# A change to a kernel

A Trainium2 kernel in raw Bass. Each change is traced through the code before it is run; then its result is given, and at the end why.

## The inputs

From the reference program:

~~~python
D_MODEL = 1024
BATCH = 1
SEQ = 512
DEPTH = 1
DEC_BATCH = 8
DEC_SEQ = 1
PAST_LEN = 4096
PAGE_SIZE = 128
D_MIX = D_MODEL
C_CONV = D_MIX // 2
C_SSM = D_MIX - C_CONV
CONV_WIDTH = 31
SSM_GROUP = 16
SSM_GROUPS = C_SSM // SSM_GROUP
SSM_STATE = 64
PEER_HEADS = 8
N_KEYS = 128
N_EXPERTS = N_KEYS * N_KEYS
PEER_TOPK = 16
D_KEY = 128
PEER_BLOCK = 128
EPS = 1e-6
DT_MIN = 1e-3
DT_MAX = 1e-1
kernel_name = "hybrid_conv_s5_peer_adaln_step"
~~~

The reference program's inputs, by name, type and shape:

~~~text
x_prompt: float32 [1, 512, 1024]
x_sample: float32 [8, 1, 1024]
state_conv: float32 [1, 8, 30, 512]
state_ssm_re: float32 [1, 8, 32, 64]
state_ssm_im: float32 [1, 8, 32, 64]
c_prompt: float32 [1, 1024]
c_sample: float32 [8, 1024]
norm1_g: float32 [1, 1024]
norm2_g: float32 [1, 1024]
w_ada: float32 [1, 1024, 6144]
b_ada: float32 [1, 6144]
w_in: float32 [1, 1024, 1536]
conv_w: float32 [1, 31, 512]
conv_b: float32 [1, 512]
conv_ln_g: float32 [1, 512]
conv_ln_b: float32 [1, 512]
ssm_lambda_re: float32 [1, 32, 64]
ssm_lambda_im: float32 [1, 32, 64]
ssm_log_dt: float32 [1, 32]
ssm_b_re: float32 [1, 32, 64, 16]
ssm_b_im: float32 [1, 32, 64, 16]
ssm_c_re: float32 [1, 32, 16, 64]
ssm_c_im: float32 [1, 32, 16, 64]
ssm_d: float32 [1, 512]
ssm_w_glu: float32 [1, 512, 512]
w_out: float32 [1, 1024, 1024]
peer_w_q: float32 [1, 1024, 1024]
peer_keys: float32 [1, 8, 2, 128, 64]
peer_u: float32 [1, 16384, 1024]
peer_v: float32 [1, 16384, 1024]
final_norm_g: float32 [1024]
w_ada_final: float32 [1024, 2048]
b_ada_final: float32 [2048]
~~~

## The kernel

This version passes the check below. Parts that the changes do not touch are left out, as marked.

~~~python
from contextlib import ExitStack
import concourse.bass as bass
from concourse import mybir
F32 = mybir.dt.float32
F32R = mybir.dt.float32r
U32 = mybir.dt.uint32
I32 = mybir.dt.int32
ALU = mybir.AluOpType
ACT = mybir.ActivationFunctionType
AX = mybir.AxisListType
P = 128
D = 1024
KD = D // P
TP, TS = 512, 8
T = TP + TS
L = 8
NC = TP // L
HALVES = ((0, TP // 2), (TP // 2, T))
CC = 512
CT = CC // P
CW = 31
SG, SQ, SN = 32, 16, 64
ST = SG * SN // P
# ... lines 24 to 27 left out
TILES = ((0, 128), (128, 256), (256, 384), (384, 452), (452, 520))
NTT = len(TILES)
EPS = 1e-6
NRAW = 4
RAW = 1024
# ... lines 33 to 70 left out
def ada(pair, first, last):
    return [("ada", PAIR * pair + KD * c + q) for q in range(first, last) for c in range(2)]
# ... lines 73 to 82 stand in the diff
FSP = {_kind: [STREAM[_n][0] for _n in SPLIT].index(_kind) for _kind in ("in", "out", "q")}
assert NSP % 2 == 0
assert NPRE % NRAW == 0
FIRST = {}
for _n, (_kind, _f) in enumerate(STREAM):
    FIRST.setdefault(_kind, _n)
def after(eng, sem, value):
    if isinstance(value, int) and value <= 0:
        return
    eng.wait_ge(sem, value)
def build(nc, dr, out):
    with ExitStack() as base:
        def sb(stack, name, shape, dt=F32):
            return stack.enter_context(nc.sbuf_tensor(name, shape, dt))
        def sem(name):
            return base.enter_context(nc.semaphore(name))
# ... lines 99 to 101 left out
        ud = nc.dram_tensor("u_shuffle", [SG, SQ, L, NC], F32, kind="Internal").ap()
# ... lines 103 to 109 left out
        ident = sb(base, "ident", [P, P])
# ... lines 111 to 117 left out
        ps = base.enter_context(nc.psum_tensor("ps", [P, 8, 512], F32))
        with ExitStack() as s5:
            with ExitStack() as lo_:
                h1lo = sb(lo_, "h1_lo", [P, KD, T], F32R)
                mixlo = sb(lo_, "mixin_lo", [P, KD, T], F32R)
            h1 = sb(s5, "h1", [P, KD, T])
            mixin = sb(s5, "mixin", [P, KD, T])
            uT = sb(s5, "uT", [P, CT, T])
            FO = sb(s5, "FO", [P, 2, ST, L, SQ])
            with ExitStack() as sp_:
                hlm = sb(sp_, "hlm", [P, 2, 2, RAW], F32R)
                rhi = sb(sp_, "rows_hi", [P, KD, T], F32R)
            ET = sb(s5, "ET", [P, 2, ST, P])
# ... lines 131 to 133 left out
            U = sb(s5, "U", [P, SG, NC + 2 * TS])
# ... lines 135 to 164 left out
        Ysb = ET[0:NC + TS, :, :, :].rearrange("p a t n -> p (a t n)").rearrange(
            "p (t i m) -> p t i m", t=CT, i=L)
        yT = h1[:, 0:CT, :]
# ... lines 168 to 173 left out
        with ExitStack() as tk:
            hl = sb(tk, "hl", [P, 2, 2, RAW], F32R)
# ... lines 176 to 182 left out
            with ExitStack() as tp:
                h2 = sb(tp, "h2", [P, 2, KD, T], F32R)
# ... lines 185 to 226 left out
        s_gw = sem("glu_weights_loaded")
# ... lines 228 to 240 left out
        s_ade = sem("modulation_rows_copied")
        s_adt = sem("modulations_transposed")
        s_mods = sem("modulations_ready")
        s_win = sem("input_projection_ready")
# ... lines 245 to 259 left out
        s_Ve = sem("chunk_inputs_copied")
# ... lines 261 to 265 left out
        s_z = sem("gelu_y_ready")
# ... lines 267 to 273 left out
        s_cpj = sem("conv_partial_sums_joined")
# ... lines 275 to 277 left out
        s_hcm = sem("conv_rows_ready")
        s_h1s = sem("h1_samples_split_hi")
        s_h1l = sem("h1_split_lo")
        s_rh = sem("rows_split_hi")
# ... lines 282 to 286 left out
        s_q = sem("query_product_ready")
        s_qe = sem("queries_copied")
        s_sc = sem("scores_ready")
        s_scd = sem("scores_half_copied")
# ... lines 291 to 334 left out
        def in_bank(w):
            return 2 * ((w + 2) % 3)
# ... lines 337 to 342 stand in the diff
                eng.wait_ge(s_wlo, 2 * n + halves)
            else:
# ... lines 345 to 365 left out
        def natural(rows):
            return rows.rearrange("p (c i) -> p i c", i=L)
# ... lines 368 to 373 left out
        def _(sp):
            def load(n):
                kind, f = STREAM[n]
                if n >= NRAW:
                    sp.wait_ge(*USED[n - NRAW])
                sp.dma_start(raw[:, n % NRAW, :], dr["w_" + kind][f]).then_inc(s_raw[n % NRAW], 16)
            sp.dma_start(par[:], dr["par"]).then_inc(s_par, 16)
            sp.dma_start(cT[:], dr["cT"]).then_inc(s_c, 16)
            for n in range(NRAW):
                load(n)
            for k in range(KD):
                sp.dma_start(x[:, k, :], dr["x"][:, k]).then_inc(s_xl, 16)
            for name, t in (("bm", bm[:]), ("cm", cm[:]), ("bada", bada[:]), ("ngain", ngain[:])):
                sp.dma_start(t, dr[name]).then_inc(s_small, 16)
            for n in range(NRAW, NPRE):
                if n == FIRST["in"] + NRAW:
                    for name, t in (("cw", cw[:]), ("cvec", cvec[:]), ("h0", h0[:])):
# ... lines 391 to 400 stand in the diff
                    sp.dma_start(keys[:], dr["keys"]).then_inc(s_keys, 16)
            for m in range(NRAW):
                sp.wait_ge(*USED[NPRE - NRAW + m])
                sp.dma_start(raw[:, m, :], dr["u"][m]).then_inc(s_raw[m], 16)
            def peer_tile(n):
                sp.dma_start(raw[:, n % NRAW, :], dr["u"][n] if n < NK else dr["v"][n - NK])\
                    .then_inc(s_raw[n % NRAW], 16)
            def v_rows(n):
                b, q = divmod(n, KD)
                dst = vrd.rearrange("(i n) d -> i n d", n=NK)[:, b * JB:(b + 1) * JB, q * P:(q + 1) * P]
                sp.dma_start(dst, dr["v"][n].rearrange("p (j d) -> p j d", d=P)).then_inc(s_vrow, 16)
            def load_gates(b):
                sp.dma_start(GBP[b % 2][:, :, :, :].rearrange("p k j t -> p (k j t)"),
                             gpd[b].rearrange("p k n -> p (k n)")).then_inc(s_gl[b % 2], 16)
            def load_act(j):
                sp.dma_start(hring[:, j % 4, :], hd[j][:, 0:ND]).then_inc(s_hl[j % 4], 16)
            stored = 0
            for m in range(NK):
                sp.wait_ge(s_wlo, 2 * (m + 1))
                peer_tile(m + NRAW)
                sp.wait_ge(s_act, NTT + m + 1)
                sp.dma_start(hd[m], actr[:, m % HR, :]).then_inc(s_hst[m % HR], 16)
                for n in range(9 * m // 8, min(9 * (m + 1) // 8, NK)):
                    v_rows(n)
                while GBLK * (stored + 1) <= tokens_before(m):
                    sp.wait_ge(s_gev, SELC + GPB * (stored + 1))
                    sp.dma_start(gpd[:, :, stored, :].rearrange("b p n -> p b n"),
# ... lines 428 to 430 left out
                if m == PRE:
                    for i in range(HR):
                        sp.wait_ge(s_hst[i], 16 * (m // HR))
                    for i in range(2):
                        sp.wait_ge(s_gst[i], 16 * ((NGS + 1 - i) // 2))
# ... lines 436 to 441 left out
                for j in H_AT.get(m - PRE, ()):
                    sp.wait_ge(s_w, j - 3)
                    load_act(j)
            for i in range(HR):
                sp.wait_ge(s_hst[i], 16 * NK // HR)
            for mm in range(NK):
                n = NK + mm
                if n + NRAW < 2 * NK:
                    lows_ready(sp, n, 2)
                    peer_tile(n + NRAW)
                if mm + 12 < NK:
                    sp.wait_ge(s_w, mm + JB + 1)
                    load_act(mm + 12)
                b = mm // JB
                if mm == 0:
                    sp.wait_ge(s_w, JB)
                    load_gates(2)
                if mm % JB == JB - 1 and b + 3 < NB:
                    sp.wait_ge(s_w, JB * (b + 2))
                    load_gates(b + 3)
            sp.wait_ge(s_hs, 3 * (KD + 1))
            for k in range(KD):
                sp.wait_ge(s_h, 2 * KD + k + 1)
                sp.dma_start(out["y"][:, k], yo[:, k, :]).then_inc(s_out, 16)
            sp.wait_ge(s_out, 16 * KD)
        @block.gpsimd
        def _(pool):
# ... lines 469 to 475 left out
            pool.memset(ident[:], 0.0)
            pool.memset(XR[:, :, L:2 * L - 1, :], 0.0)
            pool.memset(XI[:, :, L:2 * L - 1, :], 0.0)
            pool.memset(Cbd[:], 0.0)
            pool.memset(U[:, :, NC:NC + 2 * TS], 0.0)
# ... lines 481 to 483 left out
            pool.affine_select(out=ident[:], in_=ident[:], compare_op=ALU.not_equal, fill=1.0,
                               base=0, pattern=[[-1, P]], channel_multiplier=1).then_inc(s_const, 1)
            def split_lo(k, ring):
                pool.wait_ge(s_hi, k + 1)
                pool.tensor_tensor(ring[:, k % 2, 1, :], raw[:, SPLIT[k] % NRAW, :], ring[:, k % 2, 0, :].bitcast(F32),
                                   ALU.subtract).then_inc(s_lo, 1)
            def load_chunk_rows(i):
                if i < L:
                    dst, src = U[i * SQ:(i + 1) * SQ, :, 0:NC], ud[:, :, i, :]
                elif i == L:
                    dst, src = U[0:SQ, :, NC:NC + TS], usd
                else:
                    dst, src = U[P - SQ:P, :, NC + TS:NC + 2 * TS], usd
                pool.dma_start(dst, src.rearrange("g q c -> q g c")).then_inc(s_ul, 16)
            for t in range(CT):
                pool.wait_ge(s_uev, t + 1)
                pool.dma_start(ud.rearrange("(t g) q i c -> t (g q) (i c)", t=CT)[t], uT[:, t, 0:TP]).then_inc(s_ush, 16)
                pool.dma_start(usd.rearrange("(t g) q s -> t (g q) s", t=CT)[t], uT[:, t, TP:T]).then_inc(s_ush, 16)
            pool.wait_ge(s_ush, 16 * 2 * CT)
            pool.wait_ge(s_const, 1)
            for i in range(L + 2):
                load_chunk_rows(i)
            pool.wait_ge(s_hc, CT)
# ... lines 507 to 512 stand in the diff
            for k in range(2, KD):
                split_lo(FSP["out"] + k, hlm)
            def low_half(n, half):
                c = slice(512 * half, 512 * half + 512)
                pool.wait_ge(s_whi, 2 * n + half + 1)
                pool.tensor_tensor(hl[:, n % 2, 1, c], raw[:, n % NRAW, c], hl[:, n % 2, 0, c].bitcast(F32),
                                   ALU.subtract).then_inc(s_wlo, 1)
            def gather_acts(g):
                after(pool, s_wd, g - GA + 1)
# ... lines 522 to 526 left out
            def gather_v(g, c):
                tok = g * NGT + c
                if c == 0:
                    after(pool, s_vd, g - VG + 1)
# ... lines 531 to 533 left out
            for k in range(FSP["q"], NSP):
                split_lo(k, hl)
# ... lines 536 to 555 left out
        def _(act):
# ... lines 557 to 561 left out
            def modulation_rows(pair):
                act.wait_ge(s_mod, PAIR * (pair + 1))
                after(act, s_adt, pair)
                act.activation(adaR[:], ps[:, 6, :], ACT.Copy).then_inc(s_ade, 1)
            def split_hi(k, ring):
                n_ = SPLIT[k] if k < NSP else NPRE + k - NSP
                act.wait_ge(s_raw[n_ % NRAW], 16 * (n_ // NRAW + 1))
                act.activation(ring[:, k % 2, 0, :], raw[:, n_ % NRAW, :], ACT.Copy).then_inc(s_hi, 1)
# ... lines 570 to 581 left out
                                   bias=mods[:, first + k, 0:1]).then_inc(s_h, 1)
            act.wait_ge(s_xl, 16 * KD)
# ... lines 584 to 598 stand in the diff
                split_hi(FSP["in"] + t + 2, hlm)
                for h, (a, b) in enumerate(HALVES):
                    last = act.activation(uT[:, t, a:b], ps[:, in_bank(t) + h, 0:b - a], ACT.Copy)
                last.then_inc(s_uev, 1)
            for t in range(CT):
                for w in (CT + 2 * t, CT + 2 * t + 1):
                    act.wait_ge(s_win, w + 1)
                    if w + 2 < 3 * CT:
                        split_hi(FSP["in"] + w + 2, hlm)
                after(act, s_hc, t)
                for h, (a, b) in enumerate(HALVES):
                    last = act.activation(sq[:, 0, a:b], ps[:, in_bank(CT + 2 * t + 1) + h, 0:b - a], ACT.Sigmoid)
                last.then_inc(s_sig, 1)
            for e in range(20):
                if e == 12:
                    act.wait_ge(s_V, 1)
                    for a in range(2):
                        for b in range(3):
                            t0, t1 = 6 * b, min(6 * b + 6, ST)
                            act.activation(V[:, a, t0:t1, :].rearrange("p t c -> p (t c)"),
                                           ps[:, 3 * a + b, 0:(t1 - t0) * (NC + 2 * TS)], ACT.Copy).then_inc(s_Ve, 1)
                    act.wait_ge(s_cp, 1)
                    for i in range(4):
                        act.activation(csum[:, i, :], ps[:, i, :], ACT.Copy).then_inc(s_cpe, 1)
# ... lines 623 to 632 left out
                act.activation(dst, src, ACT.Copy).then_inc(s_prepe, 1)
            act.wait_ge(s_cpj, 1)
            act.activation(cv[:, CP, 0:TP], ps[:, 7, :], ACT.Identity, bias=cvec[:, 0, CP:CP + 1]).then_inc(s_cve, 1)
            modulation_rows(1)
            def chunk_outputs(e):
# ... lines 638 to 652 stand in the diff
                if t:
                    gelu_y(t - 1)
            gelu_y(CT - 1)
            split_hi(FSP["out"], hlm)
            split_hi(FSP["out"] + 1, hlm)
# ... lines 658 to 664 stand in the diff
            act.wait_ge(s_cvd, 1)
            squares("conv", cv, CT)
            root("conv")
            for t in range(CT):
# ... lines 669 to 674 stand in the diff
                    split_hi(FSP["out"] + k + 2, hlm)
                act.wait_ge(s_x1, k + 1)
# ... lines 677 to 679 left out
                if k == 3:
                    modulation_rows(2)
                if k in (5, 6):
                    split_hi(FSP["q"] + k - 5, hl)
            root("rms2")
            act.wait_ge(s_hs, KD + 1 + 1)
            act.activation(h2[:, 0, :, TP:T], h2f[:, :, TP:T], ACT.Copy).then_inc(s_h2s, 1)
            for k in range(KD):
                act.wait_ge(s_hs, KD + 1 + k + 2)
                act.activation(h2[:, 0, k, 0:TP], h2f[:, k, 0:TP], ACT.Identity,
                               bias=mods[:, SH2 + k, 0:1]).then_inc(s_h, 1)
            def peer_hi(n, half):
# ... lines 692 to 696 left out
                act.activation(hl[:, n % 2, 0, c], raw[:, n % NRAW, c], ACT.Copy).then_inc(s_whi, 1)
            for k in range(KD):
                if k == KD - 1:
                    modulation_rows(3)
                act.wait_ge(s_q, k + 1)
                if k + 2 < KD:
                    split_hi(FSP["q"] + k + 2, hl)
                for h, (a, b) in enumerate(HALVES):
                    last = act.activation(qT[:, k, a:b], ps[:, 2 * (k % 2) + h, 0:b - a], ACT.Copy)
                last.then_inc(s_qe, 1)
# ... lines 707 to 709 left out
            for t in range(NTT):
                act.wait_ge(s_sc, t + 1)
                for q in range(2):
                    part, h4 = divmod(q, 2)
                    last = act.activation(sc[0:size(t), t, 8 * h4 + part:8 * h4 + 8:2, :],
                                          ps[0:size(t), 4 * (1 - t % 2) + q, :].rearrange("p (a n) -> p a n", n=NK), ACT.Copy)
# ... lines 716 to 721 left out
            def activation(m):
                act.wait_ge(s_ph, 2 * (m + 1))
                after(act, s_hst[m % HR], 16 * (m // HR))
                for h, (a, b) in enumerate(HALVES):
                    last = act.activation(actr[:, m % HR, a:b], ps[:, 2 * (m % 2) + h, 0:b - a], ACT.Gelu_apprx_tanh)
                last.then_inc(s_act, 1)
# ... lines 728 to 731 left out
            def gate_copy(g):
# ... lines 733 to 736 left out
                act.activation(stage[:, step % 2, :, 4 * i:4 * i + 4].rearrange("p j t -> p t j"),
                               ps[:, 4 + g % 2, :].rearrange("p (t j) -> p t j", t=4), ACT.Copy).then_inc(s_gev, 1)
            def weighted_hi(j):
# ... lines 740 to 742 left out
                act.activation(WHL[j // JB % 2][:, 0, j % JB, :], wf[:, j % 2, :], ACT.Copy).then_inc(s_wh, 1)
            copied = 0
            for m in range(NK):
# ... lines 746 to 756 left out
                if m == GATE0 - 1:
                    act.wait_ge(s_selp, 1)
                    for kind in range(3):
                        act.activation(selT[:, kind, 0:ND], ps[:, 4 + kind, 0:ND], ACT.Copy).then_inc(s_gev, 1)
                if m == GCH - 3:
                    exponents(TPD, NTT, 2)
                if m == GCH - 1:
                    act.wait_ge(s_selp, 2)
                    act.activation(selT[:, :, ND:T], ps[:, 4:7, 0:NG], ACT.Copy).then_inc(s_gev, 1)
                for j in W_AT.get(m - PRE, ()):
                    weighted_hi(j)
            for mm in range(NK):
# ... lines 769 to 773 left out
                if mm in SET_END:
# ... lines 775 to 777 left out
                    act.activation(gout[:], ps[:, b:b + 2, :].rearrange("p a n -> p (a n)"), ACT.Copy).then_inc(s_go, 1)
# ... lines 779 to 784 left out
        def _(dve):
# ... lines 786 to 871 left out
            def split_lo(k):
                dve.wait_ge(s_hi, k + 1)
                dve.tensor_tensor(hlm[:, k % 2, 1, :], raw[:, SPLIT[k] % NRAW, :], hlm[:, k % 2, 0, :].bitcast(F32),
                                  ALU.subtract).then_inc(s_lo, 1)
            pw, bb = powers(PR, 1), over(Bb)
            dve.wait_ge(s_const, 1)
            dve.tensor_tensor(XR[:, :, 0:L, :], pw[0], bb[0], ALU.mult)
            tt(xt, pw[1], bb[1], ALU.mult)
            tt(XR[:, :, 0:L, :], XR[:, :, 0:L, :], xt, ALU.subtract)
            def modulations(pair):
                dve.wait_ge(s_adt, pair + 1)
                cols = ps[:, 7, :].rearrange("p (j g s) -> p g j s", j=4, g=4)[:, :, :, 0:1 + TS]
                f0 = PAIR * pair
                dve.tensor_tensor(mods[:, f0:f0 + PAIR, :].rearrange("p (g j) s -> p g j s", g=4), cols,
                                  bada[:, f0:f0 + PAIR].rearrange("p (g j o) -> p g j o", g=4, o=1).broadcast_to(
                                      [P, 4, 4, 1 + TS]), ALU.add).then_inc(s_mods, 1)
                dve.wait_ge(s_mods, pair + 1)
# ... lines 889 to 912 left out
            for g2 in range(2):
                rows = slice(64 * g2, 64 * g2 + 64)
                dve.tensor_copy(Cbd[rows, 0, :, g2, :], cm[rows, 0])
                dve.tensor_scalar(Cbd[rows, 1, :, g2, :], cm[rows, 1], -1.0, None, ALU.mult).then_inc(s_Xr, 1)
            mask = k(39)
            link(dve.tensor_reduce(mask, ident[:].rearrange("p (i q) -> p q i", q=SQ), AX.X, ALU.add))
# ... lines 919 to 922 left out
            modulations(0)
            gain(0, SC1)
            def h1_low(q):
                dve.wait_ge(s_h, q + 1)
# ... lines 927 to 935 stand in the diff
            dve.tensor_tensor(h1lo[:, :, TP:T], h1[:, :, TP:T], rhi[:, :, TP:T].bitcast(F32), ALU.subtract)\
                .then_inc(s_h1l, 1)
            for q in range(KD):
                h1_low(q)
            dve.tensor_tensor(XI[:, :, 0:L, :], pw[0], bb[1], ALU.mult)
            split_lo(FSP["in"] + 2)
            tt(xt, pw[1], bb[0], ALU.mult)
            dve.tensor_tensor(XI[:, :, 0:L, :], XI[:, :, 0:L, :], xt, ALU.add).then_inc(s_Xr, 1)
            split_lo(FSP["in"] + 3)
            dve.wait_ge(s_Xr, 3)
            for c in range(4):
                ts = slice(4 * c, 4 * c + 4)
                cmul([FO[:, 0, ts], FO[:, 1, ts]], powers(PW, 1, ts), over(cm, ts), xt[:, ts])
                split_lo(FSP["in"] + 4 + c)
            dve.tensor_scalar(FO[:, 1], FO[:, 1], -1.0, None, ALU.mult).then_inc(s_Fr, 1)
            link(dve.memset(hc[:, :, 0:CW - 1], 0.0))
            def conv_rows(t):
                dve.wait_ge(s_win, CT + 2 * t + 2)
# ... lines 954 to 964 left out
            def conv_taps(count, tiles):
                for _ in range(count):
                    left = [u for u in tiles if taps[u] < CW and u != CP]
                    if not left:
                        return
                    pair = (left[0], left[len(left) - 1])
                    t = pair[1] if pair[0] == latest[0] else pair[0]
                    latest[0] = t
                    w = taps[t]
                    if w == 0:
                        dve.wait_ge(s_hc, t + 1)
                        ins = dve.tensor_scalar(cv[:, t, 0:TP], hc[:, t, 0:TP], cw[:, t, 0:1], cvec[:, 0, t:t + 1],
                                                ALU.mult, ALU.add)
                    else:
                        dve.wait_ge(s_cv, tapped_at[t])
                        ins = dve.scalar_tensor_tensor(cv[:, t, 0:TP], hc[:, t, w:w + TP], cw[:, t, w:w + 1], cv[:, t, 0:TP],
                                                       ALU.mult, ALU.add)
                    ins.then_inc(s_cv, 1)
                    taps[t] += 1
                    tapped_at[t] = sum(taps)
                    tiles_tapped[t] = sum(taps)
            dve.wait_ge(s_late, 16 * NLATE)
            conv_rows(0)
            conv_taps(4, (0,))
            split_lo(FSP["in"] + 8)
            conv_taps(6, (0,))
            split_lo(FSP["in"] + 9)
            conv_rows(1)
            conv_taps(4, (0, 1))
            split_lo(FSP["in"] + 10)
            conv_taps(6, (0, 1))
            split_lo(FSP["in"] + 11)
            dve.wait_ge(s_ush, 16 * 2 * CT)
            link(dve.tensor_reduce(idq, ident[:].rearrange("p (b j) -> p j b", j=CQ), AX.X, ALU.add))
# ... lines 999 to 1002 left out
            conv_taps(10, (0, 1))
# ... lines 1004 to 1008 left out
            for n4 in range(CT):
                lag0 = Kt[:, n4, (L - 1) * SQ:L * SQ]
# ... lines 1011 to 1028 left out
            dve.wait_ge(s_Ve, 6)
            vr, vi = V[:, 0, :, 0:NC], V[:, 1, :, 0:NC]
# ... lines 1031 to 1036 left out
            link(dve.tensor_copy(wt[:], per_state(MAG8, NC)))
            link(dve.memset(wt[:, :, 0:1], 0.0))
# ... lines 1039 to 1045 stand in the diff
            tt(ssp[:, 0, :], V[:, 0, :, NC - 1], wt[:, :, NC - 1], ALU.subtract)
            dve.tensor_tensor(V[:, 1, :, 0:NC], W2[:, 0], R[:, 1], ALU.mult)
            tt(wt[:], W2[:, 1], R[:, 0], ALU.mult)
            tt(S[:, 1, :, 1:NC], V[:, 1, :, 0:NC - 1], wt[:, :, 0:NC - 1], ALU.add)
            dve.tensor_tensor(ssp[:, 1, :], V[:, 1, :, NC - 1], wt[:, :, NC - 1], ALU.add)
            dve.tensor_copy(S[:, :, :, NC:NC + TS], h0[:]).then_inc(s_S, 1)
            def rows_lo(c, done):
# ... lines 1053 to 1058 stand in the diff
            for t in range(CT):
                dve.wait_ge(s_gsig, t + 1)
                dve.tensor_tensor(mixin[:, CT + t, :], yT[:, t, :], uT[:, t, :], ALU.mult).then_inc(s_hsm, 1)
                conv_taps(5, tuple(range(CT)))
            conv_taps(5, tuple(range(CT)))
            rows_lo(slice(CT, KD), 1)
            conv_taps(CT * CW, tuple(range(CT)))
            dve.wait_ge(s_cve, 1)
            dve.wait_ge(s_stat, STAT["mean"])
            for h, (a, b) in enumerate(HALVES):
                mean = ps[:, 4 + h, 0:b - a].rearrange("p (o n) -> p o n", o=1).broadcast_to([P, CT, b - a])
                last = dve.scalar_tensor_tensor(cv[:, :, a:b], mean, -1.0 / CC, cv[:, :, a:b], ALU.mult, ALU.add)
            last.then_inc(s_cvd, 1)
# ... lines 1072 to 1088 stand in the diff
            def residual(f, first_gate, done):
                q, gate, bank = x[:, f, :], mods[:, first_gate + f, :], 2 * (f % 2)
# ... lines 1091 to 1100 left out
            modulations(2)
# ... lines 1102 to 1104 left out
            def h2_low(q):
                dve.wait_ge(s_h, KD + q + 1)
                dve.scalar_tensor_tensor(h2[:, 1, q, 0:TP], h2f[:, q, 0:TP], mods[:, SH2 + q, 0:1],
                                         h2[:, 0, q, 0:TP].bitcast(F32), ALU.add, ALU.subtract).then_inc(s_h2l, 1)
            apply_norm("rms2", h2f, SH2)
            dve.wait_ge(s_h2s, 1)
            dve.tensor_tensor(h2[:, 1, :, TP:T], h2f[:, :, TP:T], h2[:, 0, :, TP:T].bitcast(F32), ALU.subtract)\
# ... lines 1112 to 1114 left out
            modulations(3)
            gain(2, SCF)
            dve.wait_ge(s_h2l, KD + 1)
            def scores_half(t):
# ... lines 1119 to 1123 left out
                last.then_inc(s_scd, 1)
            for t in range(NTT):
                scores_half(t)
            dve.wait_ge(s_act, NTT)
            dve.wait_ge(s_scd, NTT)
# ... lines 1129 to 1253 left out
            def gathered_out(s):
# ... lines 1255 to 1258 left out
                for k in range(KD):
# ... lines 1260 to 1264 left out
                    done = dve.scalar_tensor_tensor(q, rows[:, 0:pj, :], mods[:, G2 + k, 0:1], q, ALU.mult, ALU.add)
                if last is not None:
                    link(done)
                    done = dve.tensor_tensor(x[:, :, TP:T], x[:, :, TP:T], smalls[:], ALU.add)
                done.then_inc(s_gox, 1)
                dve.wait_ge(s_gox, s + 1)
            def low_half(n, half):
                c = slice(512 * half, 512 * half + 512)
                dve.wait_ge(s_whi, 2 * n + half + 1)
                dve.tensor_tensor(hl[:, n % 2, 1, c], raw[:, n % NRAW, c], hl[:, n % 2, 0, c].bitcast(F32),
# ... lines 1275 to 1299 left out
        def _(pe):
            def tile(n_):
                pe.wait_ge(s_raw[n_ % NRAW], 16 * (n_ // NRAW + 1))
# ... lines 1303 to 1309 stand in the diff
                        for h in range(2):
                            g = 32 * (2 * c + h)
                            last = pe.matmul(ps[g:g + 32, 6, :], sil[:, q, :], raw[:, n_ % NRAW, h * 512:(h + 1) * 512],
                                             start=q == 0, stop=q == KD - 1)
# ... lines 1314 to 1319 stand in the diff
            PASSES = ((0, 0), (0, 1), (1, 0))
            def sum_squares(norm, q):
# ... lines 1322 to 1325 left out
            def split_dense(kind, ring, rows, taken, sem_, then=lambda t: None):
                for t in range(3 * CT if kind == "in" else KD):
                    k = FSP[kind] + t
                    pe.wait_ge(s_lo, k + 1)
                    if kind == "in":
                        if 3 <= t < 7:
                            pe.wait_ge(s_uev, t - 2)
                        elif t >= 7:
                            pe.wait_ge(s_hc, (t - 5) // 2)
                    elif t >= 2:
                        pe.wait_ge(taken, t - 1)
                    if kind == "out" and t >= 3:
                        sum_squares("rms2", t - 3)
                    bank = in_bank(t) if kind == "in" else 2 * (t % 2)
                    def products(tile, bank, first, last_, passes, ready=None):
                        for i in range(first, last_):
                            q = K_ORDER[kind][i]
                            if kind == "out" and tile == 0 and (i == 0 or i >= CT):
                                pe.wait_ge(s_rl, max(1, i - CT + 2))
                            if ready is not None:
                                pe.wait_ge(ready[0], ready[1] + i)
                            for w, r in passes:
                                for h, (a, b) in enumerate(HALVES):
                                    last = pe.matmul(ps[:, bank + h, 0:b - a],
                                                     ring[:, (FSP[kind] + tile) % 2, w, q * P:(q + 1) * P],
                                                     rows[r][:, q, a:b], start=i == 0 and (w, r) == (0, 0),
                                                     stop=i == KD - 1 and (w, r) == (0, 1))
                        return last
                    if kind == "out" and t == 0:
                        products(0, 0, 0, CT, ORDER)
                        pe.wait_ge(s_lo, k + 2)
                        products(1, 2, 0, CT, ORDER)
                    if kind != "out" and t == 0:
                        pe.wait_ge(s_h1s if kind == "in" else s_h2s, 1)
                        products(0, bank, 0, KD, HIGH, (s_h, 1 if kind == "in" else KD + 1))
                        pe.wait_ge(s_lo, k + 2)
                        products(1, in_bank(1) if kind == "in" else 2, 0, KD, HIGH)
                    if kind != "out" and t < 2:
                        last = products(t, bank, 0, KD, LOW, None if t else (s_h1l if kind == "in" else s_h2l, 2))
                    else:
                        early = kind == "out" and t < 2
                        last = products(t, bank, CT if early else 0, KD, ORDER)
                    last.then_inc(sem_, 1)
                    then(t)
# ... lines 1370 to 1383 left out
            pe.wait_ge(s_sil, 1)
            modulation_rows(0, 0, 2)
# ... lines 1386 to 1399 stand in the diff
                pe.wait_ge(s_ul, 16 * (L + 2))
                for t in range(ST):
                    for g in range(2):
                        for a in range(2):
                            c = (t % 6) * (NC + 2 * TS)
                            last = pe.matmul(ps[64 * g:64 * g + 64, 3 * a + t // 6, c:c + NC + 2 * TS],
                                             ET[:, a, t, 64 * g:64 * g + 64], U[:, 2 * t + g, :], start=True, stop=True)
                last.then_inc(s_V, 1)
            def conv_partial_sums():
# ... lines 1409 to 1414 stand in the diff
                        rows = slice(CQ * r, CQ * r + CQ)
                        last = pe.matmul(ps[o:o + CQ, i, :], tapd[rows, w, :], hc[rows, CP, w:w + TP],
                                         start=w < 4, stop=w + 4 >= CW)
                last.then_inc(s_cp, 1)
# ... lines 1419 to 1427 stand in the diff
                if e < 4:
                    for j in range(4):
# ... lines 1430 to 1433 left out
                elif e < 12:
                    for j in range(4):
                        last = pe.transpose(ps[:, bank, j * P:(j + 1) * P],
                                            X[(e - 4) // 4][:, 4 * (e % 4) + j, 0:L, :].rearrange("p m q -> p (m q)"), ident[:])
                else:
                    n4, ih = divmod(e - 12, 2)
                    pe.wait_ge(s_dg, n4 + 1)
                    for j in range(4):
# ... lines 1442 to 1449 stand in the diff
                    g = CQ * ((c + i) % 4)
                    last = pe.matmul(ps[CQ * c:CQ * c + CQ, 7, :], ident[:, g:g + CQ], csum[:, i, :],
# ... lines 1452 to 1471 stand in the diff
                pe.wait_ge(s_Ye, 2 * t + 2)
# ... lines 1473 to 1481 stand in the diff
                        last = pe.matmul(chunk_out(t, g), S[rows, a, t], FO[rows, a, t].rearrange("p i q -> p (i q)"),
                                         start=False, stop=t % 4 == 3 and a == 1)
                if t % 4 == 3:
                    last.then_inc(s_Y, 1)
                    if t > 4:
# ... lines 1487 to 1508 stand in the diff
                    modulation_columns(2)
# ... lines 1510 to 1516 stand in the diff
            pe.wait_ge(s_mods, 4)
            for t in range(NTT):
                if t >= 2:
                    pe.wait_ge(s_act, t - 1)
                    pe.wait_ge(s_scd, t - 1)
# ... lines 1522 to 1526 left out
                                         qT[rows, h, a:b], keys[rows, h, :], start=True, stop=True)
                last.then_inc(s_sc, 1)
# ... lines 1529 to 1534 stand in the diff
                        last = pe.transpose(ps[:, 4 + kind, a:b], selv[0:b - a, t, kind, :], ident[0:b - a, 0:b - a])
                last.then_inc(s_selp, 1)
            def chosen_g():
                pe.wait_ge(s_top, 2)
                pe.wait_ge(s_gev, SELC + GPB * NGS)
                for kind in range(3):
                    for t in range(TPD, NTT):
                        a, b = TILES[t]
                        last = pe.transpose(ps[:, 4 + kind, a - ND:b - ND], selv[0:b - a, t, kind, :],
                                            ident[0:b - a, 0:b - a])
# ... lines 1545 to 1561 left out
            def first_product(m):
                pe.wait_ge(s_act, NTT + m - 1)
                for q in range(KD):
                    if q % 4 == 0:
                        pe.wait_ge(s_wlo, 2 * m + q // 4 + 1)
                    for w, r in PASSES:
                        for h, (a, b) in enumerate(HALVES):
                            last = pe.matmul(ps[:, 2 * (m % 2) + h, 0:b - a], hl[:, m % 2, w, q * P:(q + 1) * P],
                                             h2[:, r, q, a:b], start=q == 0 and (w, r) == (0, 0),
                                             stop=q == KD - 1 and (w, r) == (1, 0))
                    if q % 4 == 3:
# ... lines 1573 to 1579 stand in the diff
                    chosen_d()
                if m == GCH - 1:
                    chosen_g()
            pe.wait_ge(s_act, NTT + NK)
            for mm in range(NK):
# ... lines 1585 to 1587 left out
                after(pe, s_x1, KD + mm - 1 if mm >= 2 else 0)
                if b == NB - 1 and q >= 3:
                    sum_squares("final", q - 3)
                for j in range(KD):
                    if j % 4 == 0:
                        lows_ready(pe, NK + mm, j // 4 + 1)
                    for w, r in PASSES:
                        last = pe.matmul(ps[:, mm % 2, 0:ND], hl[:, mm % 2, w, j * P:(j + 1) * P], WHL[b % 2][:, r, j, :],
# ... lines 1596 to 1600 left out
                if mm in SET_END:
                    pe.wait_ge(s_go, SET_END[mm] + 1)
                    for k in range(KD):
                        last = pe.transpose(ps[:, 2 + k // 4, (k % 4) * P:(k % 4 + 1) * P], gout[:, k * P:(k + 1) * P], ident[:])
# ... lines 1605 to 1607 left out
_OUTS = {"y": (P, KD, T), "conv_p": (P, CT, CW - 1), "conv_s": (P, CT, TS, CW - 1),
         "ssm_p": (P, 2, ST), "ssm_s": (P, 2, ST, TS)}
def layout(i):
    import numpy as np
    def cols(prompt, sample):
        chunked = prompt.reshape(NC, L, D).transpose(1, 0, 2).reshape(TP, D)
# ... lines 1614 to 1622 left out
    def states(v):
        return v.reshape(ST, P, -1).transpose(1, 0, 2)
# ... lines 1625 to 1639 left out
        "w_glu": tiles(i["ssm_w_glu"][0]),
# ... lines 1641 to 1647 left out
def kernel(**inputs):
# ... lines 1649 to 1654 left out
    dr = {n: nc.dram_tensor(f"in_{n}", a.shape, F32, kind="ExternalInput").ap() for n, a in arrays.items()}
# ... lines 1656 to 1666 left out
~~~

## The check

Each version is built for the chip and then run in the instruction-level simulator with its race detector on. The run must end, and the outputs must be finite and agree with the reference within bounds. A version can fail by a data race, a semaphore race, a deadlock, NaN or inf, wrong values, a read of memory that it has not written, or a refusal by the build. The simulator fills memory that was never written with NaN and refuses most reads of bytes that still belong to an earlier tile.

## Change 1, to the kernel above

~~~diff
--- before.py
+++ after.py
@@ -73,10 +73,10 @@
 def tiles_of(kind, *indices):
     return [(kind, f) for f in indices]
 STREAM = (ada(0, 0, KD) + tiles_of("in", 8, 9, 10, 11, 0, 4, 1, 5, 2, 6, 3, 7)
-          + ada(1, 0, KD) + tiles_of("out", 0, 1)
-          + ada(2, 0, KD) + tiles_of("out", 2, 3, 4, 5, 6, 7)
-          + tiles_of("q", 0, 1) + ada(3, 0, 2)
-          + [tile for f in range(2, KD) for tile in tiles_of("q", f) + ada(3, f, f + 1)])
+          + ada(1, 0, KD) + ada(2, 0, KD) + tiles_of("out", 0, 1, 2, 3, 4, 5, 6, 7)
+          + tiles_of("q", 0, 1) + ada(3, 0, 3)
+          + [tile for f in range(2, KD - 1) for tile in tiles_of("q", f) + ada(3, f + 1, f + 2)]
+          + tiles_of("q", KD - 1))
 NPRE = len(STREAM)
 SPLIT = [_n for _n, (_kind, _) in enumerate(STREAM) if _kind in ("in", "out", "q")]
 NSP = len(SPLIT)
@@ -337,6 +337,8 @@
         H_AT = {3: (4, 5), 4: (6, 7), 5: (8, 9), 6: (10, 11)}
         W_AT = {3: (0, 1), 4: (2, 3), 5: (4, 5), 6: (6, 7)}
         tiles_tapped = [0] * CT
+        CHUNK_BANKS = ((0, 3), (1, 4), (2, 5), (0, 3))
+        GLU_BANKS = ((1, 2), (0, 3))
         SELC = 3
         def lows_ready(eng, n, halves):
             if n < NK + 2:
@@ -391,10 +393,6 @@
                         sp.dma_start(t, dr[name]).then_inc(s_late, 16)
                     for c in range(CT):
                         sp.dma_start(stc[:, c, :, 0:CW - 1], dr["stc"][:, c]).then_inc(s_late, 16)
-                if n == FIRST["out"]:
-                    sp.wait_ge(s_cpj, 1)
-                    for w in range(CT):
-                        sp.dma_start(h1[:, CT + w, 0:CC], dr["w_glu"][w]).then_inc(s_gw, 16)
                 load(n)
                 if n == FIRST["q"] + 1:
                     sp.wait_ge(s_Y, CT)
@@ -507,6 +505,9 @@
             pool.dma_start(out["conv_p"], hc[:, :, TP:TP + CW - 1]).then_inc(s_os, 16)
             for c in range(CT):
                 pool.dma_start(out["conv_s"][:, c], stc[:, c, :, 1:CW]).then_inc(s_os, 16)
+            pool.wait_ge(s_cpj, 1)
+            for w in range(CT):
+                pool.dma_start(h1[:, CT + w, 0:CC], dr["w_glu"][w]).then_inc(s_gw, 16)
             pool.wait_ge(s_S, 2)
             pool.dma_start(out["ssm_p"], ssp[:]).then_inc(s_os, 16)
             pool.dma_start(out["ssm_s"], ssn[:]).then_inc(s_os, 16)
@@ -584,15 +585,14 @@
             squares("rms1", x, KD)
             root("rms1")
             modulation_rows(0)
+            split_hi(FSP["in"], hlm)
             act.wait_ge(s_hs, 1)
             act.activation(rhi[:, :, TP:T], h1[:, :, TP:T], ACT.Copy).then_inc(s_h1s, 1)
             for k in range(KD):
                 act.wait_ge(s_hs, k + 2)
                 act.activation(rhi[:, k, 0:TP], h1[:, k, 0:TP], ACT.Identity,
                                bias=mods[:, SH1 + k, 0:1]).then_inc(s_h, 1)
-                if k == 0:
-                    split_hi(FSP["in"], hlm)
-                if k == 4:
+                if k == 6:
                     split_hi(FSP["in"] + 1, hlm)
             for t in range(CT):
                 act.wait_ge(s_win, t + 1)
@@ -638,15 +638,15 @@
                 b, g2 = divmod(e, 2)
                 act.wait_ge(s_Y, b + 1)
                 act.activation(Ysb[:, b].rearrange("p i (g h q) -> p g h i q", h=2, q=SQ)[:, :, g2],
-                               ps[0:NC + TS, 4 * g2 + b, :].rearrange("p (g i q) -> p g i q", g=4, i=L),
+                               ps[0:NC + TS, CHUNK_BANKS[b][g2], :].rearrange("p (g i q) -> p g i q", g=4, i=L),
                                ACT.Copy).then_inc(s_Ye, 1)
             def gelu_y(t):
                 act.wait_ge(s_yt, t + 1)
                 for h in range(2):
                     act.activation(yT[:, t, h * 256:(h + 1) * 256].rearrange("p (i c) -> p i c", i=4),
-                                   ps[:, 4 * h + t, 0:4 * (NC + TS)].rearrange("p (i c) -> p i c", i=4)[:, :, 0:NC],
+                                   ps[:, CHUNK_BANKS[t][h], 0:4 * (NC + TS)].rearrange("p (i c) -> p i c", i=4)[:, :, 0:NC],
                                    ACT.Gelu_apprx_tanh)
-                act.activation(yT[:, t, TP:T], ps[:, t, NC:NC + TS], ACT.Gelu_apprx_tanh).then_inc(s_z, 1)
+                act.activation(yT[:, t, TP:T], ps[:, CHUNK_BANKS[t][0], NC:NC + TS], ACT.Gelu_apprx_tanh).then_inc(s_z, 1)
             for t in range(CT):
                 chunk_outputs(2 * t)
                 chunk_outputs(2 * t + 1)
@@ -658,7 +658,7 @@
             for t in range(CT):
                 act.wait_ge(s_glu, t + 1)
                 for h, (a, b) in enumerate(HALVES):
-                    last = act.activation(uT[:, t, a:b], ps[:, 2 * (t % 2) + h, 0:b - a], ACT.Sigmoid)
+                    last = act.activation(uT[:, t, a:b], ps[:, GLU_BANKS[t % 2][h], 0:b - a], ACT.Sigmoid)
                 last.then_inc(s_gsig, 1)
             act.wait_ge(s_hsm, CT)
             act.activation(rhi[:, CT:KD, :], mixin[:, CT:KD, :], ACT.Copy).then_inc(s_rh, 1)
@@ -669,6 +669,8 @@
                 act.wait_ge(s_cn, t + 1)
                 act.activation(mixin[:, t, :], mixin[:, t, :], ACT.Silu,
                                scale=cvec[:, 1, t:t + 1], bias=cvec[:, 2, t:t + 1]).then_inc(s_hcm, 1)
+                act.wait_ge(s_hcm, t + 1)
+                act.activation(rhi[:, t, :], mixin[:, t, :], ACT.Copy).then_inc(s_rh, 1)
             for k in range(KD):
                 if k + 2 < KD:
                     act.wait_ge(s_mix, k + 1)
@@ -927,9 +929,9 @@
                 dve.scalar_tensor_tensor(h1lo[:, q, 0:TP], h1[:, q, 0:TP], mods[:, SH1 + q, 0:1],
                                          rhi[:, q, 0:TP].bitcast(F32), ALU.add, ALU.subtract).then_inc(s_h1l, 1)
             def first_splits(q):
-                if q == 1:
+                if q == 0:
                     split_lo(FSP["in"])
-                if q == 6:
+                if q == 7:
                     split_lo(FSP["in"] + 1)
             apply_norm("rms1", h1, SH1, first_splits)
             dve.wait_ge(s_h1s, 1)
@@ -1039,7 +1041,6 @@
             wtf = wt[:, :, :].rearrange("p t c -> p (t c)")
             for a in range(2):
                 link(dve.tensor_tensor_scan(W2f[:, a, :], wtf, W2f[:, a, :], 0.0, ALU.mult, ALU.add))
-            modulations(1)
             dve.tensor_tensor(V[:, 0, :, 0:NC], W2[:, 0], R[:, 0], ALU.mult)
             tt(wt[:], W2[:, 1], R[:, 1], ALU.mult)
             dve.tensor_tensor(S[:, 0, :, 1:NC], V[:, 0, :, 0:NC - 1], wt[:, :, 0:NC - 1], ALU.subtract)
@@ -1053,6 +1054,7 @@
                 dve.wait_ge(s_rh, done)
                 dve.tensor_tensor(mixlo[:, c, :], mixin[:, c, :], rhi[:, c, :].bitcast(F32),
                                   ALU.subtract).then_inc(s_rl, 1)
+            modulations(1)
             conv_taps(AFTER_SCAN, tuple(range(CT)))
             split_lo(FSP["out"])
             split_lo(FSP["out"] + 1)
@@ -1072,17 +1074,13 @@
             dve.wait_ge(s_cvd, 1)
             reciprocals("conv", CC)
             dve.wait_ge(s_rstd, RSTD["conv"])
-            def conv_split(t):
-                dve.wait_ge(s_hcm, t + 1)
-                dve.tensor_copy(rhi[:, t, :], mixin[:, t, :]).then_inc(s_rh, 1)
-                rows_lo(t, t + 2)
             for t in range(CT):
                 dve.tensor_tensor(mixin[:, t, 0:TP].rearrange("p (i c) -> p i c", i=L), natural(cv[:, t, 0:TP]),
                                   natural(rstd[:, 0:TP]), ALU.mult)
                 dve.tensor_tensor(mixin[:, t, TP:T], cv[:, t, TP:T], rstd[:, TP:T], ALU.mult).then_inc(s_cn, 1)
                 if t:
-                    conv_split(t - 1)
-            conv_split(CT - 1)
+                    rows_lo(t - 1, t + 1)
+            rows_lo(CT - 1, CT + 1)
             a1 = [PW[:, a, :, 1:2].broadcast_to([P, ST, TS]) for a in (0, 1)]
             cmul([ssn[:, 0], ssn[:, 1]], a1, [h0[:, 0], h0[:, 1]], wt[:, :, 0:TS])
             dve.tensor_tensor(ssn[:], ssn[:], V[:, :, :, NC + TS:NC + 2 * TS], ALU.add).then_inc(s_S, 1)
@@ -1303,7 +1301,7 @@
             def modulation_rows(pair, first, last_):
                 for q in range(first, last_):
                     if q == 0:
-                        after(pe, s_mods, pair)
+                        after(pe, s_ade, pair)
                     for c in range(2):
                         n_ = STREAM.index(("ada", PAIR * pair + KD * c + q))
                         tile(n_)
@@ -1314,6 +1312,7 @@
                         last.then_inc(s_mod, 1)
             def modulation_columns(pair):
                 pe.wait_ge(s_ade, pair + 1)
+                after(pe, s_mods, pair)
                 for j in range(4):
                     last = pe.transpose(ps[:, 7, j * P:(j + 1) * P], adaR[:, j * P:(j + 1) * P], ident[:])
                 last.then_inc(s_adt, 1)
@@ -1386,14 +1385,18 @@
             pe.wait_ge(s_const, 1)
             for q in range(KD):
                 sum_squares("rms1", q)
-                if q % 4 == 3:
-                    modulation_rows(0, 2 + q // 4, 3 + q // 4)
-            modulation_rows(0, 4, KD)
+                if q % 2 == 1:
+                    modulation_rows(0, 2 + q // 2, 3 + q // 2)
+            modulation_rows(0, 6, KD)
             modulation_columns(0)
-            split_dense("in", hlm, (rhi, h1lo), None, s_win)
+            def second_modulations(t):
+                if t >= 10:
+                    modulation_rows(1, t - 10, t - 9)
+            split_dense("in", hlm, (rhi, h1lo), None, s_win, second_modulations)
             pe.wait_ge(s_Xr, 3)
             pe.wait_ge(s_hc, CT - 1)
             X = (XR, XI)
+            PAIR_AT = {4: 2, 8: 3, 14: 6, 17: 7}
             def chunk_inputs():
                 pe.wait_ge(s_prepe, 12)
                 pe.wait_ge(s_hc, CT)
@@ -1409,6 +1412,8 @@
                 pe.wait_ge(s_tapd, 1)
                 pe.wait_ge(s_hc, CT)
                 for w in range(CW):
+                    if w == 16:
+                        modulation_rows(1, 5, 6)
                     i = w % 4
                     for r in range(4):
                         o = CQ * ((r + i) % 4)
@@ -1419,9 +1424,11 @@
             for e in range(20):
                 if e == 12:
                     chunk_inputs()
-                    modulation_rows(1, 0, 2)
+                    modulation_rows(1, 4, 5)
                     pe.wait_ge(s_Ve, 6)
                     conv_partial_sums()
+                if e in (4, 8, 14, 17):
+                    modulation_rows(1, PAIR_AT[e], PAIR_AT[e] + 1)
                 if e >= 2:
                     pe.wait_ge(s_prepe, e - 1)
                 bank = 4 + e % 2
@@ -1442,8 +1449,6 @@
                         m = L - 1 - (4 * ih + j)
                         last = pe.transpose(ps[:, bank, j * P:(j + 1) * P], Kt[:, n4, m * SQ:m * SQ + P], ident[:])
                 last.then_inc(s_prep, 1)
-                if e == 15:
-                    modulation_rows(1, 2, 3)
             pe.wait_ge(s_cpe, 4)
             for i in range(4):
                 for c in range(4):
@@ -1452,20 +1457,17 @@
                                      start=i == 0, stop=i == 3)
             last.then_inc(s_cpj, 1)
             pe.wait_ge(s_prepe, 20)
-            modulation_rows(1, 3, 5)
             def chunk_out(t, g):
-                return ps[0:NC + TS, 4 * g + t // 4, (t % 4) * P:(t % 4 + 1) * P]
+                return ps[0:NC + TS, CHUNK_BANKS[t // 4][g], (t % 4) * P:(t % 4 + 1) * P]
             def direct_chunks(g, first, last_):
                 for t in range(first, last_):
                     pe.matmul(chunk_out(t, g), U[:, 2 * t + g, 0:NC + TS], Tm[:, 2 * t + g, :], start=t % 4 == 0, stop=False)
-            pe.wait_ge(s_Ve, 6)
-            direct_chunks(0, 0, ST)
-            modulation_rows(1, 5, KD)
-            direct_chunks(1, 0, ST // 2)
+            direct_chunks(0, 0, 3 * ST // 4)
             pe.wait_ge(s_cve, 1)
             modulation_columns(1)
-            pe.wait_ge(s_mods, 2)
-            direct_chunks(1, ST // 2, ST)
+            modulation_rows(2, 0, 2)
+            direct_chunks(1, 0, 3 * ST // 4)
+            modulation_rows(2, 2, 4)
             pe.wait_ge(s_S, 1)
             pe.wait_ge(s_Fr, 1)
             def y_rows(t):
@@ -1473,9 +1475,13 @@
                 for i in range(L):
                     n = NC + TS if i == 0 else NC
                     c = (i % 4) * (NC + TS)
-                    last = pe.transpose(ps[:, 4 * (i // 4) + t, c:c + n], Ysb[0:n, t, i, :], ident[0:n, 0:n])
+                    last = pe.transpose(ps[:, CHUNK_BANKS[t][i // 4], c:c + n], Ysb[0:n, t, i, :], ident[0:n, 0:n])
                 last.then_inc(s_yt, 1)
             for t in range(ST):
+                if t == 3 * ST // 4:
+                    pe.wait_ge(s_z, 1)
+                    direct_chunks(0, t, ST)
+                    direct_chunks(1, t, ST)
                 for a in range(2):
                     for g in range(2):
                         rows = slice(64 * g, 64 * g + 64)
@@ -1487,22 +1493,21 @@
                         y_rows(t // 4 - 1)
             y_rows(CT - 1)
             pe.wait_ge(s_gw, 16 * CT)
-            pe.wait_ge(s_z, 2)
+            pe.wait_ge(s_z, 3)
             for w in range(CT):
                 if w >= 2:
                     pe.wait_ge(s_gsig, w - 1)
                 for q in range(CT):
-                    if w == 0 and q >= 2:
-                        pe.wait_ge(s_z, q + 1)
+                    if w == 0 and q == CT - 1:
+                        pe.wait_ge(s_z, CT)
                     for h, (a, b) in enumerate(HALVES):
-                        last = pe.matmul(ps[:, 2 * (w % 2) + h, 0:b - a], h1[:, CT + w, q * P:(q + 1) * P], yT[:, q, a:b],
+                        last = pe.matmul(ps[:, GLU_BANKS[w % 2][h], 0:b - a], h1[:, CT + w, q * P:(q + 1) * P], yT[:, q, a:b],
                                          start=q == 0, stop=q == CT - 1)
                 last.then_inc(s_glu, 1)
-            modulation_rows(2, 0, KD - 1)
+            modulation_rows(2, 4, KD)
             order = (CP, 0, 1, 2)
             column_sums(lambda q: cv[:, order[q], :], CT,
                         lambda q: (s_cve, 1) if order[q] == CP else (s_cv, tiles_tapped[order[q]]), False)
-            modulation_rows(2, KD - 1, KD)
             column_sums(sq_rows, CT, lambda q: (s_sq, SQ_BEFORE["conv"] + q + 1), True)
             def third_modulations(t):
                 if t == 4:
@@ -1510,7 +1515,9 @@
             split_dense("out", hlm, (rhi, mixlo), s_x1, s_mix, third_modulations)
             for q in range(KD - 3, KD):
                 sum_squares("rms2", q)
-            split_dense("q", hl, (h2[:, 0], h2[:, 1]), s_qe, s_q, lambda t: modulation_rows(3, t + 1 if t else 0, min(t + 2, KD)))
+            modulation_rows(3, 0, 3)
+            split_dense("q", hl, (h2[:, 0], h2[:, 1]), s_qe, s_q,
+                        lambda t: modulation_rows(3, t + 2, t + 3) if 0 < t < KD - 2 else None)
             modulation_columns(3)
             pe.wait_ge(s_keys, 16)
             pe.wait_ge(s_qe, KD)
@@ -1529,6 +1536,7 @@
             def chosen_d():
                 pe.wait_ge(s_top, 1)
                 pe.wait_ge(s_act, NTT)
+                pe.wait_ge(s_scd, NTT)
                 for kind in range(3):
                     for t in range(TPD):
                         a, b = TILES[t]
@@ -1573,7 +1581,7 @@
                         last.then_inc(s_ph, 1)
                     if slot_token(m, q) is not None:
                         token(slot_token(m, q))
-            pe.wait_ge(s_scd, NTT)
+            pe.wait_ge(s_scd, NTT - 1)
             for m in range(NK):
                 first_product(m)
                 if m == GATE0 - 1:
~~~

### Trace

1. Diff in order.
- `STREAM`: `ada(2)` moves ahead of all `out` tiles; `ada(3)` is redistributed among the q tiles.
- `CHUNK_BANKS` and `GLU_BANKS` are added.
- SP: the `s_cpj` wait and `w_glu` loads (`s_gw`, h1[4:8]) leave SP and go to the Pool queue.
- ACT: `split_hi(FSP["in"])` comes before the h1 copy; the second split goes from k=4 to k=6.
- ACT: chunk, gelu and GLU reads use the new banks; the conv rhi copies (`s_rh`) move from DVE to ACT.
- DVE: `first_splits` indices become 0 and 7; `modulations(1)` moves after S; `conv_split` is replaced by `rows_lo`.
- PE: row groups wait on `s_ade` and the columns also on `s_mods`; pair 0 rows are interleaved differently; pair 1 rows spread from dense "in" t=10 to e=17; pair 2 has q 0..3 before S and q 4..7 after GLU; chunk and GLU banks change; pair 3 rows shift; `s_scd` waits shift.

2. Stream indices. ada(0) is 0..15, in is 16..27, ada(1) 28..43, ada(2) 44..59, out 60..67, q0 and q1 68..69, ada(3,0,3) 70..75. Five groups of q plus two ada give 76..90, and q7 is 91. NPRE = 92, and 92 % 4 = 0, so that assertion holds. NSP is 12+8+8 = 28, even.

3. First part, pair 0. Does the PE order match the stream? Rows 0,1 come first, then rows 2,3,4,5 after q=1,3,5,7, then 6,7. That is 16 tiles in order. ACT `split_hi` of tile 16 comes after `modulation_rows(0)`, which waits `s_mod` 16, so tile 12 is consumed and tile 16 can load. For the second split, ACT at k=6 has waited `s_hs` 8. DVE's matching `split_lo` is at q=7. The body of `apply_norm` is left out, but one sample plus columns 0..6 gives 8 before column 7, so nothing circular is visible.

4. Pair 1 rows. Dense "in" t=10 takes tiles 28,29 and t=11 takes 30,31. Those loads need slots of tiles 24..27, the last four "in" tiles. `s_lo` for the product of the same t has been waited by then, so the slots that its rows need are free. Then e=4 gives q=2, e=8 q=3, e=12 q=4, w=16 q=5, e=14 q=6, e=17 q=7: in order, ending with `s_mod` = 32. These all write bank 6. Neighbours: in_bank uses 0..5, chunk inputs 3*a + t//6 use 0..5, partial sums 0..3, preparation transposes 4 and 5, and csum 7. Interleaving at w=16 therefore shares no bank with an open conv group. The start flag at q=0 clears only bank 6 and its quadrants.

5. Chunk banks. Direct chunks for t<12 use banks 0,1,2 for g=0 and 3,4,5 for g=1. The removed `s_Ve` wait was already made at e=12; `s_cpe` 4 covers banks 0..3, and `s_prepe` 20 covers 4 and 5. t=12..15 reuse banks 0 and 3, guarded by `s_z` 1, whose increment is on the last gelu of t=0. Bank 7: `modulation_columns(1)` follows `s_cve` 1, after ACT has read it. Pair 2's first rows wait `s_ade` 2, so bank 6 has been read out. DVE `modulations(1)` waits `s_adt` 2, which PE issues before its `s_S` wait, so there is no cycle there.

6. Now the ring across pair 2 and "out". PE consumes q=0..1 and q=2..3 of pair 2 before `pe.wait_ge(s_S, 1)`: tiles 44..51, taking `s_mod` to 40. The t loop and `y_rows` contain no modulation rows. The next call is `modulation_rows(2, 4, KD)`, placed after the whole GLU loop. Tile 52 is thus unread until GLU ends.

7. What does SP reach meanwhile? `load(n)` runs `sp.wait_ge(*USED[n - NRAW])` in order. The building of `USED` is left out; a tile's slot is released by its consumer, which for an ada tile is the PE matmul that increments `s_mod`. Tiles 52..55 load once 48..51 are used. Tile 56 needs tile 52 used, which has not happened. SP stops there, with 60 unloaded.

8. Does anyone need tile 60 earlier? ACT, after `gelu_y(CT - 1)`, issues `split_hi(FSP["out"], hlm)` and `split_hi(FSP["out"] + 1, hlm)`, both unchanged. FSP["out"] is 12 and SPLIT[12] = 60, so `act.wait_ge(s_raw[n_ % NRAW], 16 * (n_ // NRAW + 1))` is `s_raw[0]` >= 16*16 = 256. Slot 0 has received tiles 0,4,...,52, that is 14 loads and a value of 224. ACT blocks.

9. Does PE get through GLU without ACT? `s_z` 3 and 4 are met, because all gelus precede the split. `s_gw` needs Pool's four loads, behind `s_cpj` 1, which is already reached. w=0 writes banks 1 and 2, w=1 banks 0 and 3. At w=2, `pe.wait_ge(s_gsig, w - 1)` needs `s_gsig` >= 1. Its producer is the ACT sigmoid loop after the two `split_hi` calls, so it stays 0. PE blocks before `modulation_rows(2, 4, KD)`.

10. The cycle is PE (w=2) on `s_gsig`, ACT on `s_raw[0]` = 256, SP on the use of tile 52, and back to PE. Could the old order have had it? Old stream: out 0,1 stood at 44,45, directly after ada(1), and needed only tiles 40,41 of pair 1 used, which PE did before GLU. The reorder puts sixteen tiles in front while PE consumes eight before GLU. Even with four slots loaded ahead, only tiles up to 55 arrive. DVE also stops, at `split_lo(FSP["out"])` on `s_hi`.

11. Remaining places, briefly. ACT's rhi conv copy waits `s_hcm` t+1 after its own Silu, and `rows_lo(t-1, t+1)` waits `s_rh`, with counts 1 for the upper half plus t. `chosen_d` gains the `s_scd` NTT wait, covering the relaxed NTT-1. These come later than the stop.

12. Weighing: no conflict was found in the printed lines before the GLU loop. The circular wait does not depend on timing, because all three queues wait in program order. The forecast is a deadlock at the third GLU tile.

Verdict before the run: it deadlocks (chance of passing: 3 in 100).

### Result

The version deadlocked.

~~~text
DeadlockException: Deadlock detected!
simulate(): machine quiescent with 64 timeline(s) still parked — deadlock:
  core 0 I-11837: parked on SemWait { wait: SyncWait { sync_type: semaphore, id: 148, ant_name: Some("glu_sigmoid_ready"), wait_mode: sem_ge_imm, wait_value: Some(1), wait_reg: None }, receive_overhead_ns: 29 }
  core 0 I-1556: parked on SemWait { wait: SyncWait { sync_type: semaphore, id: 141, ant_name: Some("chunk_states_ready"), wait_mode: sem_ge_imm, wait_value: Some(2), wait_reg: None }, receive_overhead_ns: 8 }
  core 0 I-182: parked on SemWait { wait: SyncWait { sync_type: semaphore, id: 120, ant_name: Some("modulation_tile_summed"), wait_mode: sem_ge_imm, wait_value: Some(41), wait_reg: None }, receive_overhead_ns: 0 }
[cut]
~~~

## Trying a fix

Steps 6 to 10 found it: `glu_sigmoid_ready` 1 is PE at w=2, and `modulation_tile_summed` 41 is SP waiting for tile 52. Loading tiles 60 and 61 requires tiles 56 and 57 used, so pair 2's remaining rows must precede the GLU loop. The message is cut.

~~~diff
--- before.py
+++ after.py
@@ -1493,4 +1493,5 @@
                         y_rows(t // 4 - 1)
             y_rows(CT - 1)
+            modulation_rows(2, 4, KD)
             pe.wait_ge(s_gw, 16 * CT)
             pe.wait_ge(s_z, 3)
@@ -1505,5 +1506,4 @@
                                          start=q == 0, stop=q == CT - 1)
                 last.then_inc(s_glu, 1)
-            modulation_rows(2, 4, KD)
             order = (CP, 0, 1, 2)
             column_sums(lambda q: cv[:, order[q], :], CT,
~~~

PE now uses tiles 52 to 59 before GLU, needing only SP's loads and `s_ade` 2, already waited for. SP can then load 60 to 63, ACT splits two of them and reaches the sigmoids. Bank 6 is outside the chunk and GLU banks, and `s_mod` still ends the pair at 48. The remaining risk is a later fault that the stop hid, in the moved conv copies, the pair 3 rows or left-out lines. Chance of passing: 84 in 100.

The patched version passed the check.

The pass confirms that the printed cycle is gone and that nothing it hid fails this check; the patched version was not run on a chip. The patch cures the fault, but "remaining rows must precede the GLU loop" is too wide: tiles 56 and 57 are q = 6, so q = 7 need not move. It gives up pair 2's rows between GLU and the column sums, and keeps q 0 to 3 before `s_S`. Moving the rows is also not the only cure. By the printed code, placing ACT's two `split_hi` calls for `out` after its sigmoid loop would break the cycle too, since the sigmoids wait only on `s_glu`.

## Why change 1 failed

The rule comes from the code: each queue stops at its own wait, and tile n of the `raw` ring loads only after tile n - 4 is used. An instruction that needs tile n must therefore not stand ahead of work that the use of tile n - 4 waits for. Before the change the `out` tiles 0 and 1 followed pair 1 directly, and PE had used the tiles that they needed before GLU. A chip would hang too, since the waits cannot be met; the Trainium skill page on debugging hangs lists unsatisfiable semaphore waits as a cause.

The trace in hindsight. The deciding steps are 6 to 10, and they hold. Step 7 rested on the left-out building of `USED`; the wait for 41 agrees with it, as the ninth tile of pair 2. Step 9's claim that Pool had passed `s_cpj` is supported by a wait on "chunk_states_ready" for 2, which is Pool's next one after its `w_glu` loads. Step 3 left the body of `apply_norm` open, and both runs got past it. The places that step 11 put after the stop ran to the end in the patched version, which passed.

To carry over. When tiles are reordered in a shared in-order ring, count for each consumer how many earlier tiles must be used before its tile can load, and check that those uses do not stand behind something that consumer's own queue must still produce.
